# A change to a kernel

A Trainium2 kernel in raw Bass. Each change is traced through the code before it is run; then its result is given, and at the end why.

## The inputs

From the reference program:

~~~python
D_MODEL = 1024
BATCH = 1
SEQ = 512
DEPTH = 1
NSA_HEADS = 8
NSA_KV_GROUPS = 2
NSA_HEAD_DIM = 64
CMP_LEN = 32
CMP_STRIDE = 16
CMP_HIDDEN = 256
SEL_BLOCK = 64
SEL_TOPK = 16
WINDOW = 512
MLA_HEADS = 8
MLA_NOPE = 64
MLA_ROPE = 32
MLA_V = 64
MLA_Q_RANK = 384
MLA_KV_RANK = 256
ROPE_THETA = 10000.0
D_FF = 4 * D_MODEL
Q_BLOCK = 128
EPS = 1e-6
FORCE_BONUS = 1000.0
NSA_HG = NSA_HEADS // NSA_KV_GROUPS
NSA_Q_DIM = NSA_HEADS * NSA_HEAD_DIM
NSA_KV_DIM = NSA_KV_GROUPS * NSA_HEAD_DIM
IN_SPLITS = (NSA_Q_DIM, NSA_KV_DIM, NSA_KV_DIM, NSA_KV_DIM, NSA_KV_DIM, NSA_KV_DIM, NSA_KV_DIM,
             3 * NSA_HEADS, MLA_Q_RANK, MLA_KV_RANK, MLA_ROPE, D_MODEL, D_MODEL)
IN_DIM = sum(IN_SPLITS)
MIX_WIDTH = D_MODEL
M_HEADS = 4
M_HEAD_DIM = (MIX_WIDTH // 2) // M_HEADS
M_WIDTH = M_HEADS * M_HEAD_DIM
CONV_WIDTH = 4
CHUNK = 64
D_HEADS = 4
D_HEAD_DIM = (MIX_WIDTH // 2) // (2 * D_HEADS)
D_WIDTH = D_HEADS * 2 * D_HEAD_DIM
P_HEADS = 8
N_KEYS = 128
P_TOPK = 16
def setup_inputs(seed=0):
    out = dict(first_inputs(seed))
    for name, value in second_inputs(seed + 1).items():
        if name != "x":
            out[name + "_2"] = value
    return out
def setup_inputs(seed=0):
    import zlib
    import numpy as np
    out = dict(_drawn_inputs(seed))
    spreads = {}
    factors = {'b_ada': 3.286,
     'g_mix': 4.855,
     'pe_ck': 8.0,
     'w_ck1': 2.669,
     'pe_cv': 6.224,
     'g_cq': 8.0,
     'g_ckv': 8.0,
     'ada_b_2': 3.416,
     'norm1_g_2': 8.0,
     'conv_b_2': 25.184,
     'mlstm_norm_g_2': 8.0,
     'lambda_q1_2': 3.866,
     'lambda_k1_2': 3.61,
     'lambda_q2_2': 4.738,
     'lambda_k2_2': 4.072,
     'diff_norm_g_2': 8.0,
     'norm2_g_2': 8.0,
     'peer_w_query_2': 3.432,
     'peer_sub_keys_2': 3.425,
     'peer_u_2': 3.867,
     'peer_v_2': 3.453,
     'final_g_2': 8.416}
    for name, (base, spread) in spreads.items():
        noise = np.random.default_rng([zlib.crc32(name.encode()), seed]).standard_normal(out[name].shape)
        drawn = base * np.exp(spread * noise) if base else spread * noise
        out[name] = __import__('jax').numpy.asarray(drawn.astype(out[name].dtype))
    for name, factor in factors.items():
        out[name] = (out[name] * factor).astype(out[name].dtype)
    return out
~~~

## The kernel

This version passes the check below. Parts that the changes do not touch are left out, as marked.

~~~python
from contextlib import ExitStack
import numpy as np
import concourse.bass as bass
from concourse import mybir
ALU = mybir.AluOpType
ACT = mybir.ActivationFunctionType
AXX = mybir.AxisListType.X
F32 = mybir.dt.float32
U32 = mybir.dt.uint32
P = 128
D = 1024
S = 512
T = S // P
KD = D // P
# ... lines 15 to 17 left out
NH, NG, HG, DH = 8, 2, 4, 64
# ... lines 19 to 71 left out
PARAMS = [("c", 8), ("b_ada", 48), ("g_mix", 8), ("g_mlp", 8), ("g_cq", 3), ("g_ckv", 2), ("c2", 8),
          ("ada_b2", 48), ("n1g", 8), ("n2g", 8), ("convw", 32), ("convb", 8), ("mng", 4), ("dng", 1),
          ("ck2", 128), ("cv2", 128), ("pek", 16), ("pev", 16), ("gb_i", 1), ("gb_f", 1), ("g_final", 8), ("lam", 256), ("quad", 12), ("pick", 34), ("gsum", 64)]
# ... lines 75 to 85 left out
NORMS = [("x", 8), ("cq", 3), ("ckv", 2), ("mid", 8), ("fin", 16), ("n2", 8)]
SHIFTED = ["x", "mid", "fin", "n2"]
ROOTS_BEFORE = {_n: _i + (_i > 4) for _i, (_n, _w) in enumerate(NORMS)}
NORM0, _o = {}, 0
for _i, (_n, _w) in enumerate(NORMS):
    NORM0[_n] = (_o, _i)
    _o += _w
SUMMED = {"mid": 1, "fin": 2, "n2": 1}
STAT0, ADD0, _o, _a = {}, {}, 0, 0
for _n, _w in NORMS:
    STAT0[_n], ADD0[_n] = _o, _a
    _o += 2 * SUMMED[_n] if _n in SUMMED else _w
    _a += 6 * SUMMED.get(_n, 0)
def build(nc, ap, out):
    with ExitStack() as ctx:
# ... lines 101 to 104 left out
        PS = ctx.enter_context(nc.psum_tensor("PS", [P, 8, 512], F32))
        ring = [sb(f"ring{i}", [P, BLK]) for i in range(2)]
        xT = sb("xT", [P, KD, S])
        hT = sb("hT", [P, KD, S])
# ... lines 109 to 112 left out
        stat = sb("stat", [P, 2 * P])
        modc = sb("modc", [P, 48])
        modc2 = sb("modc2", [P, 48])
        scl = sb("scl", [P, 16])
# ... lines 117 to 129 left out
        def prow(name, a=0, b=None, rows=slice(0, P)):
            w = dict(PARAMS)[name]
            return prm[rows, PCOL[name] + a:PCOL[name] + (w if b is None else b)]
        def const(name, rows=slice(0, P)):
            return cst[rows, CCOL[name]:CCOL[name] + dict(CONSTS)[name]]
# ... lines 135 to 190 left out
        rows = [area(64 + 8 * j, 2 * D) for j in range(6)] + [ring[j // 2][:, (j % 2) * 2 * D:(j % 2 + 1) * 2 * D] for j in range(4)]
# ... lines 192 to 210 left out
        def small(a, n, rows=slice(0, P)):
            return smalls[rows, a:a + n]
# ... lines 213 to 239 left out
        nrm_sq, nrm_add, nrm_mm, nrm_ms, nrm_rt, nrm_inv, nrm_spread, nrm_h, nrm_sh = (
            sem(n) for n in ("nrm_sq", "nrm_added", "nrm_mm", "nrm_ms", "nrm_rt", "nrm_inv", "nrm_spread", "nrm_h", "nrm_shifted"))
# ... lines 242 to 264 left out
        def tile(i):
            return slice(i * P, (i + 1) * P)
        def bank(b, n=512, rows=slice(0, P)):
            return PS[rows, b, 0:n]
        def block_arrived(pe, n):
            pe.wait_ge(w_loaded[n % 2], 16 * (n // 2 + 1))
        def norm_act(act, name, src, n, dst=None, shift=None, ready=None, second=None, between=None):
            b, k = NORM0[name]
            parts = SUMMED.get(name, 0)
            if parts:
                act.wait_ge(nrm_mm, STAT0[name])
            for c in range(n):
                if ready is not None:
                    ready(c)
                if parts == 0:
                    if b + c >= 2:
                        act.wait_ge(nrm_mm, b + c - 1)
                    act.activation(sq[:, c % 2, :], src(c), ACT.Square).then_inc(nrm_sq, 1)
                for p in range(parts):
                    if c >= 2:
                        act.wait_ge(nrm_add, ADD0[name] + (c - 2) * parts + p + 1)
                    act.activation(sqsum[:, p, :] if c == 0 else sq[:, p, :], src(c), ACT.Square,
# ... lines 287 to 289 left out
            act.activation(stat[:, 0:m], stat[:, 0:m], ACT.Sqrt).then_inc(nrm_rt, 1)
            if between is not None:
                between()
            if shift is not None:
                for c in range(n):
                    act.wait_ge(nrm_h, b + c + 1)
                    act.activation(dst(c), dst(c), ACT.Identity, bias=shift(c)).then_inc(nrm_sh, 1)
        def norm_pe(pe, name, n):
            b, k = NORM0[name]
            if k:
                pe.wait_ge(nrm_ms, k)
            for c in range(n):
                pe.wait_ge(nrm_sq, b + c + 1)
                for q in range(4):
                    ins = pe.matmul(PS[32 * q:32 * q + 32, 7, 0:P], ones[:, 0:32], sq[:, c % 2, tile(q)],
                                    start=(c == 0), stop=(c == n - 1))
                ins.then_inc(nrm_mm, 1)
        def norm_pe_sums(pe, name):
            b, k = NORM0[name]
            parts = SUMMED[name]
            pe.wait_ge(nrm_ms, k)
            pe.wait_ge(nrm_add, ADD0[name] + 6 * parts)
            for p in range(parts):
                for q in range(4):
                    ins = pe.matmul(PS[32 * q:32 * q + 32, 7, tile(p)], ones[:, 0:32], sqsum[:, p, tile(q)],
                                    start=(p == 0), stop=False)
                ins.then_inc(nrm_mm, 1)
        def norm_pe_last(pe, name):
            b, k = NORM0[name]
            parts = SUMMED[name]
            for p in range(parts):
                pe.wait_ge(nrm_sq, b + 7 * parts + p + 1)
                for q in range(4):
# ... lines 323 to 334 stand in the diff
            b, parts = NORM0[name][0], SUMMED[name]
            for p in range(parts):
                dve.wait_ge(nrm_sq, b + c * parts + p + 1)
                if c >= 2:
                    dve.wait_ge(nrm_add, ADD0[name] + (c - 2) * parts + p + 1)
                dve.tensor_tensor(sqsum[:, p, :], sqsum[:, p, :], sq[:, p, :], ALU.add).then_inc(nrm_add, 1)
        def norm_inverse(dve, name, n):
            b, k = NORM0[name]
            dve.wait_ge(nrm_mm, STAT0[name] + (2 * SUMMED[name] if name in SUMMED else n))
            if b:
                dve.wait_ge(nrm_h, b)
            dve.tensor_scalar(stat[:, 0:P], bank(7, P), 1.0 / (n * P), EPS, ALU.mult, ALU.add).then_inc(nrm_ms, 1)
            dve.wait_ge(nrm_rt, k + 1)
            dve.reciprocal(stat[:, 0:P], stat[:, 0:P]).then_inc(nrm_inv, 1)
        def norm_apply(dve, name, src, n, dst, gain, between=None):
            dve.wait_ge(nrm_spread, ROOTS_BEFORE[name] + 1)
# ... lines 351 to 357 stand in the diff
            norm_apply(dve, name, src, n, dst, gain)
        def ada_buffer(n):
            return (adaw + adaw2)[n] if n < 4 else (adaw if n < 12 else adaw2)[n % 2]
        def ada_column(n):
            return 4 * ((n + 2) % 4)
        def ada_total(n):
            return adas[:, n % 4, :] if n < 12 else adas2[:, n - 12, :]
        def ada_sum(dve, own, n, vec):
            if n < 4:
                dve.wait_ge(ada_first[n], 16)
            else:
                dve.wait_ge(ada_loaded[n % 2], 16 * (n // 2 - 1))
            if n in (4, 5):
                dve.wait_ge(ada_taken, n - 3)
            if 6 <= n < 12:
                dve.wait_ge(ada_rowed, 1 if n < 8 else 2)
            count = 6 if n in (2, 3) else KD
            w = ada_buffer(n).rearrange("p (k m) -> p k m", k=KD)
            total = ada_total(n)
            own(dve.tensor_scalar(total, w[:, 0, :], vec(0), None, ALU.mult))
            for k in range(1, count):
                ins = dve.scalar_tensor_tensor(out=total, in0=w[:, k, :], scalar=vec(k), in1=total,
                                               op0=ALU.mult, op1=ALU.add)
                if k < count - 1:
                    own(ins)
            ins.then_inc(ada_summed, 1)
        def ada_last_parts(pe, n):
            pe.wait_ge(ada_first[n], 16)
            w = ada_buffer(n).rearrange("p (k m) -> p k m", k=KD)
            for k in range(6, KD):
                pe.matmul(PS[32 * (n - 2):32 * (n - 1), 4, :], prow("c", k, k + 1).to_broadcast([P, 32]), w[:, k, :],
                          start=(k == 6), stop=False)
        def ada_close(pe):
# ... lines 391 to 395 left out
            for m in range(4):
                ins = pe.matmul(PS[:, 6, m:8:4], adac[0:64, tile(m)], prow("quad")[0:64, 0:2], start=True, stop=True)
# ... lines 398 to 404 left out
        def ada_rows(pe, n0, row, last):
            pe.wait_ge(ada_summed, n0 + 4)
            for q in range(4):
                ins = pe.matmul(PS[32 * q:32 * q + 32, 4, :], prow("pick")[:, 2 - row:34 - row], ada_total(n0 + q),
                                start=(row == 0), stop=last)
            ins.then_inc(ada_rowed, 1)
        def ada_columns(pe, nth, src, dst, nrow):
            pe.wait_ge(ada_copied, nth)
            for m in range(4):
                ins = pe.matmul(dst[:, m:16 * nrow:4], src[:, tile(m)], prow("quad")[:, 0:4 * nrow], start=True, stop=True)
            ins.then_inc(ada_taken, 1)
        def ada_bias(dve, own, dst, c, done, sums, bias):
            dve.wait_ge(ada_taken, done)
            own(dve.tensor_tensor(dst[:, c], sums, bias[:, c], ALU.add))
        def chunk_pe(pe, name, j, lhs, rhs, dst=None, n=512, pre=None):
            if EV0[name] + j >= 2:
                pe.wait_ge(evac, EV0[name] + j - 1)
            o = bank(j % 2, n) if dst is None else dst
# ... lines 423 to 453 left out
        class Attention:
            def __init__(self, name, units, kind, probT):
                self.units, self.kind, self.name, self.probT = units, kind, name, probT
                self.last = [u for u in range(len(units)) if u + 1 == len(units) or units[u + 1]["tile"] != units[u]["tile"]]
# ... lines 458 to 463 left out
                self.banks_free = sem(f"{name}_banks_free")
# ... lines 465 to 469 left out
            def pe(self, pe):
                U = self.units
                for u in range(len(U) + 10):
# ... lines 473 to 479 left out
                    if 0 <= v < len(U):
# ... lines 481 to 483 left out
                        if v - 7 in self.last:
# ... lines 485 to 491 left out
                    if 0 <= v < len(U):
                        pe.wait_ge(self.copied, v + 1)
                        t = U[v]["tile"]
                        if t > 0 and (v - 1) in self.last:
                            pe.wait_ge(self.banks_free, t)
# ... lines 497 to 501 left out
                    if v in self.last:
# ... lines 503 to 508 left out
            def act(self, act):
                U = self.units
                for u in range(len(U) + 10):
                    if u - 9 in self.last and self.out_act is not None:
# ... lines 513 to 532 left out
                    if u - 6 in self.last and self.root is not None:
# ... lines 534 to 536 left out
            def dve(self, dve, own):
                U = self.units
                for u in range(len(U) + 10):
                    if u - 9 in self.last and self.out_dve is not None:
# ... lines 541 to 545 left out
                    if u - 5 in self.last:
# ... lines 547 to 563 left out
                    if u - 7 in self.last and self.finish_b is not None:
# ... lines 565 to 568 left out
        class Pairs:
            def __init__(self, name, pairs, probT, out):
                self.pairs, self.probT, self.out = pairs, probT, out
                self.last = [p for p in range(len(pairs)) if p + 1 == len(pairs) or pairs[p + 1]["tile"] != pairs[p]["tile"]]
# ... lines 573 to 580 left out
            def pe(self, pe):
                U = self.pairs
                for u in range(len(U) + 5):
# ... lines 584 to 602 left out
                    if 0 <= v < len(U):
                        t = U[v]["tile"]
                        pe.wait_ge(self.copied, 2 * v + 2)
                        if t > 0 and v - 1 in self.last:
# ... lines 607 to 611 left out
            def act(self, act):
                U = self.pairs
                for u in range(len(U) + 5):
# ... lines 615 to 627 left out
                    if v in self.last:
# ... lines 629 to 648 left out
        def pair_unit(t, q, k, bias, scale, v, o, gain, probT, opens, closes):
            n = (t + 1) * P
            def share(dve, own, m):
                own(dve.reciprocal(inv6[:, m:m + 1], rsum6[:, m:m + 1]))
                if gain is None:
                    return dve.tensor_scalar(soft[:, m, 0:n], soft[:, m, 0:n], inv6[:, m:m + 1], None, ALU.mult)
                return dve.tensor_scalar(soft[:, m, 0:n], soft[:, m, 0:n], inv6[:, m:m + 1], gain, ALU.mult, ALU.mult)
# ... lines 656 to 665 left out
        def nsa_pairs():
            U = []
            for t in range(T):
                def compressed(g, t=t):
# ... lines 670 to 672 left out
                    def weigh(dve, own, b, m):
# ... lines 674 to 678 left out
                        ins = dve.tensor_tensor(s3, s3, mx.unsqueeze(2).to_broadcast([P, HG, NC]), ALU.subtract)
                        return ins
                    def share(dve, own, m):
# ... lines 682 to 687 left out
                        ins = dve.tensor_tensor(e3, e3, cm.unsqueeze(2).to_broadcast([P, HG, NC]), ALU.mult)
# ... lines 689 to 698 left out
                for br in range(2):
                    for c in range(HG):
                        def head(g, br=br, c=c, t=t):
                            rows = slice(g * DH, (g + 1) * DH)
                            r = 24 * t + 8 * (br + 1) + HG * g + c
                            return pair_unit(
                                t, zT[rows, c, tile(t)], zT[rows, 4 + br, 0:(t + 1) * P],
                                alibi[:, HG * g + c, (T - 1 - t) * P:S], NSA_SCALE,
                                lambda kb: vtok[:, kb, br * P + g * DH:br * P + (g + 1) * DH],
                                PS[rows, 6, tile(c)], gtok[:, r:r + 1], probN, False, br == 1 and c == HG - 1)
# ... lines 709 to 721 left out
        class Differences:
            def __init__(self, units):
                self.units = units
                self.last = [u for u in range(len(units)) if u + 1 == len(units) or units[u + 1]["tile"] != units[u]["tile"]]
                self.scored, self.weighed, self.exped, self.mixed = (
                    sem(f"dif_{n}") for n in ("scored", "weighed", "exped", "mixed"))
                self.turned, self.copied, self.summed, self.banks_free = (
                    sem(f"dif_{n}") for n in ("turned", "copied", "summed", "banks_free"))
                self.ms_ready, self.root_ready, self.tok_ready, self.tok_turned, self.tok_out = (
                    sem(f"dif_{n}") for n in ("ms_ready", "root_ready", "tok_ready", "tok_turned", "tok_out"))
            def pe(self, pe):
                U = self.units
                for u in range(len(U) + 9):
                    if u < len(U):
# ... lines 736 to 738 left out
                        for p in range(2):
                            rows = slice(p * DH, (p + 1) * DH)
                            ins = pe.matmul(PS[:, 2 * (u % 2) + p, 0:n], dqk[rows, h, tile(t)], dqk[rows, 4 + h, 0:n],
# ... lines 742 to 753 left out
                    if 0 <= v < len(U):
                        h, t = U[v]["head"], U[v]["tile"]
                        pe.wait_ge(self.copied, v + 1)
                        if t > 0 and v - 1 in self.last:
                            pe.wait_ge(self.banks_free, t)
# ... lines 759 to 763 left out
                    if v in self.last:
# ... lines 765 to 771 left out
            def act(self, act):
                U = self.units
                for u in range(len(U) + 9):
# ... lines 775 to 780 left out
                            act.activation(soft[:, m, 0:n], soft[:, m, 0:n], ACT.Exp, scale=-1.0, bias=nmx6[:, m:m + 1],
                                           accum_out=rsum6[:, m:m + 1] if p else first_sum[:, own1:own1 + 1]).then_inc(self.exped, 1)
                    v = u - 2
                    if 0 <= v < len(U):
                        n = U[v]["keys"]
                        act.wait_ge(self.turned, v + 1)
                        if v >= 2:
                            act.wait_ge(self.summed, v - 1)
                        act.activation(probT2[:, v % 2, 0:n], bank(4, n), ACT.Copy).then_inc(self.copied, 1)
                    if u - 5 in self.last:
                        t = U[u - 5]["tile"]
                        act.wait_ge(self.ms_ready, t + 1)
                        act.activation(ss4[:, 0:4], ss4[:, 0:4], ACT.Sqrt).then_inc(self.root_ready, 1)
            def dve(self, dve, own):
                U = self.units
                for u in range(len(U) + 9):
                    if u - 8 in self.last:
                        t = U[u - 8]["tile"]
                        dve.wait_ge(self.tok_turned, t + 1)
                        dve.tensor_scalar(catT[:, MH:2 * MH, tile(t)], bank(7).rearrange("p (c t) -> p c t", c=4),
                                          prow("dng"), 1.0 - 0.2, ALU.mult, ALU.mult).then_inc(self.tok_out, 1)
                    self.fill_dve(dve, u)
                    if u - 4 in self.last:
                        t = U[u - 4]["tile"]
                        dve.wait_ge(self.summed, u - 3)
                        shares = first_sum[:, 4 * (t % 2):4 * (t % 2) + 4]
# ... lines 807 to 814 stand in the diff
                        if u >= 3:
                            dve.wait_ge(self.turned, u - 2)
                        for p in range(2):
                            m = 2 * (u % 3) + p
                            dve.tensor_tensor_reduce(soft[:, m, 0:n], PS[:, 2 * (u % 2) + p, 0:n], mask[:, (T - 1 - t) * P:S],
                                                     -NSA_SCALE, BIG, ALU.add, ALU.min, nmx6[:, m:m + 1]).then_inc(self.weighed, 1)
                    v = u - 1
                    if 0 <= v < len(U):
                        n, m = U[v]["keys"], 2 * (v % 3)
                        dve.wait_ge(self.exped, 2 * v + 2)
                        own1 = 4 * (U[v]["tile"] % 2) + U[v]["head"]
                        own(dve.reciprocal(inv6[:, m:m + 1], rsum6[:, m + 1:m + 2]))
                        own(dve.scalar_tensor_tensor(out=inv6[:, m + 1:m + 2], in0=inv6[:, m:m + 1], scalar=lamc[:, 7:8],
# ... lines 828 to 833 stand in the diff
                        own(dve.reciprocal(ss4[:, 0:4], ss4[:, 0:4]))
                        dve.tensor_tensor(heads(otok, MH), heads(otok, MH), per_head(ss4[:, 0:4], MH, P), ALU.mult)\
                           .then_inc(self.tok_ready, 1)
            fill_pe = fill_dve = None
        def mlstm_units():
            U = []
            for t in range(T):
                for h in range(MH):
                    n = (t + 1) * P
                    r = 24 * (t % 2) + h
                    def decay(act, b, h=h, t=t):
                        nm = tok8[:, 8 * t + h:8 * t + h + 1]
                        if t > 0:
                            act.activation(sneg[:, b, 0:t * P], abc[:, h, 0:t * P], ACT.Exp, bias=nm)
                        return act.activation(sneg[:, b, tile(t)], abcm[:, h, tile(t)], ACT.Exp, bias=nm)
                    U.append(dict(
                        tile=t, tcols=n, trows=P,
                        scores=lambda b, h=h, t=t, n=n: [(qk2[:, h, tile(t)], qk2[:, 4 + h, 0:n], PS[:, b, 0:n])],
                        exp=decay,
                        weigh=lambda dve, own, b, m, n=n, r=r: dve.tensor_tensor_reduce(
                            prob[:, m, 0:n], PS[:, b, 0:n], sneg[:, m, 0:n], float(P) ** -0.5, 0.0,
                            ALU.mult, ALU.add, rs[:, r:r + 1]),
                        turns=lambda b, m, t=t: [(PS[:, 2 + b, tile(kb)], prob[:, m, tile(kb)], P) for kb in range(t + 1)],
                        values=lambda b, h=h, t=t: [(PS[:, 4, tile(h)],
                                                     [(probT2[:, b, tile(kb)], mv[:, kb, tile(h)]) for kb in range(t + 1)])]))
            return U
        def per_head(a, n, w):
            return a.unsqueeze(2).to_broadcast([P, n, w])
# ... lines 862 to 867 left out
        def head_ms(dve, own, att):
            own(dve.tensor_tensor(otmp, otok, otok, ALU.mult))
            own(dve.tensor_reduce(ss4[:, 0:4], heads(otmp, MH), AXX, ALU.add))
            dve.tensor_scalar(ss4[:, 0:4], ss4[:, 0:4], 1.0 / P, EPS, ALU.mult, ALU.add).then_inc(att.ms_ready, 1)
        def mls_finish(dve, own, t):
# ... lines 873 to 878 left out
            ins.then_inc(mls.banks_free, 1)
            dve.wait_ge(mls.banks_free, t + 1)
            head_ms(dve, own, mls)
# ... lines 882 to 887 left out
        def mls_out(dve, own, t, b):
            for h in range(MH):
                ins = dve.scalar_tensor_tensor(out=catT[:, h, tile(t)], in0=PS[:, b, tile(h)], scalar=prow("mng", h, h + 1),
# ... lines 891 to 893 left out
        def gab_pe(pe, u):
            j, part = u // 2, u % 2
# ... lines 896 to 898 left out
            if part == 0:
# ... lines 900 to 904 left out
            for k in range(4 * part, 4 * part + 4):
                ins = pe.matmul(bank(7), w[:, k, tile(j % 4)], hT[:, k, :], start=(k == 0), stop=(k == KD - 1))
            if part == 1:
# ... lines 908 to 913 left out
        def on_pe_part(pe, u):
            j, part = u // 2, u % 2
            if j >= 8:
                return
            if part == 0:
# ... lines 919 to 923 left out
            for k in range(2 * part, 2 * part + 2):
                ins = pe.matmul(bank(7), w[:, k, tile(j)], onT[:, k, :], start=(k == 0), stop=(k == 3))
            if part == 1:
# ... lines 927 to 934 left out
        def in2b_pe(pe, u):
            j, part = u // 2, u % 2
# ... lines 937 to 939 left out
            if part == 0:
# ... lines 941 to 945 left out
            for k in range(4 * part, 4 * part + 4):
                lhs, rhs = (w[:, k, tile(j % 4)], hT[:, k, :]) if j < 8 else (hT[:, k, tile(j - 8)], w[:, k, :])
                ins = pe.matmul(bank(5 + j % 2), lhs, rhs, start=(k == 0), stop=(k == KD - 1))
            if part == 1:
# ... lines 950 to 956 left out
        def out2_pe(pe, u):
            for j, parts in enumerate(OUT2_AT):
                for part in range(2):
                    if parts[part] == u:
                        out2_part(pe, j, part)
        def out2_part(pe, j, part):
            g = BLOCK0["out2"] + j // 4
            if part == 0:
# ... lines 965 to 969 left out
            for k in range(2 * part, 2 * part + 2):
                ins = pe.matmul(bank(6), w[:, k, tile(j % 4)], catT[:, k, :], start=(k == 0), stop=(k == 3))
            if part == 1:
# ... lines 973 to 978 left out
        def take_out2(dve, j, products):
            return dve.scalar_tensor_tensor(out=xT[:, j, :], in0=products, scalar=modc2[:, 16 + j:17 + j],
                                            in1=xT[:, j, :], op0=ALU.mult, op1=ALU.add)
# ... lines 982 to 1012 left out
        def _(sp):
# ... lines 1014 to 1021 left out
            for half in range(2):
                cols = slice(half * D // 2, (half + 1) * D // 2)
# ... lines 1024 to 1027 left out
        def _(pe):
# ... lines 1029 to 1034 left out
            norm_spread_pe(pe, "x")
# ... lines 1036 to 1038 left out
            for n in range(4):
# ... lines 1040 to 1042 left out
                for m in range(4 if n < 3 else 2):
                    chunk_pe(pe, name, 4 * n + m, [w[:, k, tile(m)] for k in range(KD)], [hT[:, k, :] for k in range(KD)],
# ... lines 1045 to 1047 left out
            for t in range(T):
                chunk_pe(pe, name, 14 + t, [hT[:, k, tile(t)] for k in range(KD)],
# ... lines 1050 to 1052 left out
                if t == 1:
                    norm_spread_pe(pe, "cq")
                    norm_pe(pe, "ckv", 2)
                if t == 2:
# ... lines 1057 to 1061 left out
                    norm_spread_pe(pe, "ckv")
# ... lines 1063 to 1073 left out
            for r in range(2):
                q = slice(64 * r, 64 * r + 62)
# ... lines 1076 to 1080 left out
            for g in range(NG):
                for hc in range(2):
                    ins = pe.matmul(PS[g * DH:(g + 1) * DH, 0, 128:128 + NC], prow("ck2", hc * DH, (hc + 1) * DH),
# ... lines 1084 to 1086 left out
            for g in range(NG):
                for hc in range(2):
                    ins = pe.matmul(PS[0:NC, 1, 128 + g * DH:128 + (g + 1) * DH],
                                    hidv[:, hc * 62 + g * NC:hc * 62 + (g + 1) * NC],
                                    prow("cv2", hc * DH, (hc + 1) * DH), start=(hc == 0), stop=(hc == 1))
# ... lines 1092 to 1105 left out
                pe.wait_ge(lifted, 7 + c)
                chunk_pe(pe, "uq", 8 + c, [w[:, k, tile(c)] for k in range(2)], [ckvT[:, k, :] for k in range(2)])
            for t in range(T):
                chunk_pe(pe, "uq", 12 + t, [ckvT[:, k, tile(t)] for k in range(2)], [w[:, k, 512:1024] for k in range(2)],
                         dst=bank(4 + t % 2))
            passes(pe, "pe")
            pe.wait_ge(lifted, 12)
            pe.wait_ge(evac, EV0["uq"] + 12)
            mla.pe(pe)
            fence(pe, "pe")
            block_arrived(pe, BLOCK0["om"])
            w = ring[BLOCK0["om"] % 2][:, :].rearrange("p (k m) -> p k m", k=4)
            for m in range(8):
                chunk_pe(pe, "on", 8 + m, [w[:, k, tile(m)] for k in range(4)], [omT[:, k, :] for k in range(4)])
            layer_pe(pe, "out1", 2, KD, lambda k: yT[:, k, :], pre=lambda k: pe.wait_ge(y_tmp, k + 1),
                     after=lambda j: norm_pe_sums(pe, "mid") if j == KD - 1 else None)
            norm_pe_last(pe, "mid")
            norm_spread_pe(pe, "mid")
            layer_pe_loop(pe, "fc1", 8, KD, lambda k: hT[:, k, :], pre=lambda k: normed(pe, "mid", k))
            fence(pe, "pe")
            def after_fc2(j):
                if j == KD - 1:
                    norm_pe_sums(pe, "fin")
                if j in (3, 5, 6):
                    i = (3, 5, 6).index(j)
                    ada_rows(pe, 12 + 4 * i, i, i == 2)
# ... lines 1132 to 1143 stand in the diff
                                        start=(k % 2 == 0), stop=(k % 2 == 1))
                    ins.then_inc(gate_made, 1)
                g = BLOCK0[name] + n
                block_arrived(pe, g)
                w = ring[g % 2][:, :].rearrange("p (k m) -> p k m", k=KD)
                for m in range(4):
                    j = 4 * n + m + (4 * n + m > 8)
                    if j == 10:
                        pe.wait_ge(gate_parts, 1)
                        chunk_pe(pe, name, 9, [prow("gsum")], [zparts], dst=PS[0:64, 1, :])
                    if n == 2:
                        chunk_pe(pe, name, j, [hT[:, k, tile(m)] for k in range(KD)], [w[:, k, :] for k in range(KD)])
                    else:
                        chunk_pe(pe, name, j, [w[:, k, tile(m)] for k in range(KD)], [hT[:, k, :] for k in range(KD)],
                                 pre=(lambda k: normed(pe, "fin", k)) if j == 0 else None)
                    if j == 14:
                        pe.wait_ge(gr, 1)
                        for h in range(MH):
                            ins = pe.matmul(PS[:, 2 + h, :], const("sel", slice(0, 4))[:, tile(h)], grow[0:4, 4, :],
                                            start=True, stop=True)
                        ins.then_inc(gr_pe, 1)
                    if j == 15:
                        pe.wait_ge(gr_act, 3)
                        for t in range(T):
                            pe.transpose(PS[:, 6, 8 * t:8 * t + 4], grow[0:4, 6, tile(t)], ident[0:4, 0:4])
# ... lines 1169 to 1181 left out
            norm_spread_pe(pe, "n2")
# ... lines 1183 to 1186 left out
            def turn(src, t, half, b):
                for c in range(4):
                    ins = pe.transpose(PS[:, b, tile(c)], src[:, 4 * half + c, tile(t)], ident)
                return ins
            for i, (half, c) in enumerate(QUERIES):
# ... lines 1192 to 1195 left out
                chunk_pe(pe, "pq", i, [w[:, k, tile(c % 4)] for k in range(KD)],
                         [hT[:, k, 256 * half:256 * half + 256] for k in range(KD)], n=256,
# ... lines 1198 to 1205 left out
                if i == 1:
                    for b in range(2):
                        turn(hT, 0, b, 6 + b).then_inc(tt_pe, 1)
            pe.wait_ge(tt_ev, 2)
            for k in range(KD):
                ins = pe.matmul(PS[:, 6 + k // 4, tile(k % 4)], modc2[:, 40 + k:41 + k].to_broadcast([P, P]), ident,
# ... lines 1212 to 1218 left out
            def values(n0, n1):
                for n in range(n0, n1):
# ... lines 1221 to 1229 left out
                    for b in range(2):
                        ins = pe.matmul(bank(6 + b), diag[:, k % NDIAG, :], rows[slot_of(n)][:, D + b * 512:D + (b + 1) * 512],
# ... lines 1232 to 1235 left out
            for t in range(T):
# ... lines 1237 to 1240 left out
                if t + 1 < T:
                    for half in range(2):
                        ins = turn(hT, t + 1, half, half)
# ... lines 1244 to 1246 left out
                for half in range(2):
                    ins = turn(xT, t, half, half)
# ... lines 1249 to 1254 left out
        def _(act):
# ... lines 1256 to 1258 left out
            act.activation(scl[:, 8:16], prow("c2"), ACT.Silu).then_inc(silu_c, 1)
# ... lines 1260 to 1264 left out
            norm_act(act, "x", lambda c: xT[:, c, :], KD, lambda c: hT[:, c, :], lambda c: modc[:, c:c + 1],
# ... lines 1266 to 1268 left out
            for dst, src in ((alibi, ap["alibi"]), (biasc, ap["biasc"])):
                act.dma_start(dst, src).then_inc(tables, 16)
# ... lines 1271 to 1290 left out
            for r in range(2):
                q = slice(64 * r, 64 * r + 62)
# ... lines 1293 to 1312 left out
            norm_act(act, "mid", lambda c: xT[:, c, :], KD, lambda c: hT[:, c, :], lambda c: modc[:, 24 + c:25 + c],
# ... lines 1314 to 1320 left out
            norm_act(act, "fin", lambda c: xT[:, c, :], KD, lambda c: hT[:, c, :], lambda c: modc2[:, c:c + 1],
                     ready=lambda c: act.wait_ge(evac, EV0["fc2"] + c + 1), second=lambda c: prow("g_final", c, c + 1))
            n = "in2a"
            for j in range(17):
# ... lines 1325 to 1337 left out
                if 3 <= j < 11:
                    c = j - 3
                    act.wait_ge(cv_sum, c + 1)
                    act.activation(qk2[:, c, :], qk2[:, c, :], ACT.Silu, bias=prow("convb", c, c + 1))
# ... lines 1342 to 1362 left out
            norm_act(act, "n2", lambda c: xT[:, c, :], KD, lambda c: hT[:, c, :], lambda c: modc2[:, 24 + c:25 + c],
# ... lines 1364 to 1367 left out
            def gate_exps(head):
                t, s16 = head // PH, slice(PK * (head % PH), PK * (head % PH) + PK)
# ... lines 1370 to 1428 left out
        def _(dve):
# ... lines 1430 to 1432 left out
            for n in range(3):
                ada_sum(dve, own, n, lambda k: prow("c", k, k + 1))
            ada_bias(dve, own, modc, slice(8, 16), 2, PS[:, 5, 8:16], prow("b_ada"))
            own(dve.scalar_tensor_tensor(out=scl[:, 0:8], in0=modc[:, 8:16], scalar=1.0, in1=prow("g_mix"),
                                         op0=ALU.add, op1=ALU.mult))
            norm_inverse(dve, "x", KD)
            ada_sum(dve, own, 3, lambda k: prow("c", k, k + 1))
            def shift_columns():
                ada_bias(dve, own, modc, slice(0, 8), 3, PS[:, 6, 0:8], prow("b_ada"))
                dve.sem_inc(shift_ready, 1)
            norm_apply(dve, "x", lambda c: xT[:, c, :], KD, lambda c: hT[:, c, :], lambda c: scl[:, c:c + 1],
                       between=shift_columns)
            for n in range(4, 12):
                ada_sum(dve, own, n, lambda k: prow("c", k, k + 1))
            dve.wait_ge(evac, EV0["in1"] + 8)
            for r in range(2):
                src = zT[:, 6 + r, :]
                for g in range(NG):
                    dve.tensor_copy(stk[r][0:64, g, :], src[g * DH:(g + 1) * DH, :]).then_inc(c_stk, 1)
                    dve.tensor_copy(stk[r][64:128, g, 0:S - 1], src[g * DH:(g + 1) * DH, 1:S]).then_inc(c_stk, 1)
                dve.wait_ge(c_stk, 4 * r + 4)
                for a in range(2):
                    tok = stk[r].rearrange("p g (j s) -> p g j s", s=16)[:, :, a:a + NC, 0:16:2]
                    pos = prow("pek" if r == 0 else "pev", 8 * a, 8 * a + 8)
                    for g in range(NG):
                        ins = dve.tensor_tensor(win[r][:, 8 * a:8 * a + 8, g, :], tok[:, g, :, :].rearrange("p j b -> p b j"),
                                                pos.unsqueeze(2).to_broadcast([P, 8, NC]), ALU.add)
                    ins.then_inc(c_win, 1)
            rope_k, rope_s = slice(64, 96), slice(96, 128)
            def rotate(src, dst):
                own(dve.tensor_tensor(rt[rope_k, 0, :], src[rope_k, :], const("rope", rope_k), ALU.mult))
                own(dve.tensor_tensor(rt[rope_k, 1, :], src[rope_s, :], const("rope", rope_s), ALU.mult))
                return dve.tensor_tensor(dst, rt[rope_k, 0, :], rt[rope_k, 1, :], ALU.add)
            norm_dve(dve, "cq", lambda c: zT[:, 8 + c, :], 3, lambda c: cqT[:, c, :], lambda c: prow("g_cq", c, c + 1))
            norm_dve(dve, "ckv", lambda c: zT[:, 11 + c, :], 2, lambda c: ckvT[:, c, :], lambda c: prow("g_ckv", c, c + 1))
            fence(dve, "dve")
            own(rotate(zT[:, 13, :], krot[rope_k, :]))
            ada_bias(dve, own, modc, slice(16, 48), 4, PS[:, 1, 256:288], prow("b_ada"))
# ... lines 1471 to 1501 left out
            def residual(name, mod, gcol, norm, before=None, done=0):
                for j in range(8):
# ... lines 1504 to 1508 left out
                    dve.scalar_tensor_tensor(out=xT[:, j, :], in0=bank(j % 2), scalar=mod[:, gcol + j:gcol + j + 1],
                                             in1=xT[:, j, :], op0=ALU.mult, op1=ALU.add).then_inc(evac, 1)
            residual("out1", modc, 16, "mid")
            own(dve.scalar_tensor_tensor(out=scl[:, 0:8], in0=modc[:, 32:40], scalar=1.0, in1=prow("g_mlp"),
                                         op0=ALU.add, op1=ALU.mult))
            norm_dve(dve, "mid", lambda c: xT[:, c, :], KD, lambda c: hT[:, c, :], lambda c: scl[:, c:c + 1])
# ... lines 1515 to 1519 left out
                    dve.wait_ge(mm_done, i * 8 + (MM0["fc1"] + j + 1))
                    dve.wait_ge(fc_sq, i * 8 + (j + 1))
                    dve.tensor_scalar(rbuf[:, j % 2, :], bank(j % 2), 0.0, None, ALU.max).then_inc(evac, 1)
            fence(dve, "dve")
            def second_ada(j):
                if j < 6:
                    for n in (12 + 2 * j, 13 + 2 * j):
                        ada_sum(dve, own, n, lambda k: scl[:, 8 + k:9 + k])
                if j == 7:
                    dve.wait_ge(ada_rowed, 6)
                    dve.tensor_copy(adas2[:, 0, :], bank(4)).then_inc(ada_copied, 1)
            dve.wait_ge(silu_c, 1)
            residual("fc2", modc, 40, "fin", second_ada)
            ada_bias(dve, own, modc2, slice(0, 48), 5, PS[:, 5, 0:48], prow("ada_b2"))
            own(dve.scalar_tensor_tensor(out=scl[:, 0:8], in0=modc2[:, 8:16], scalar=1.0, in1=prow("n1g"),
                                         op0=ALU.add, op1=ALU.mult))
            own(dve.tensor_tensor(scl[:, 0:8], scl[:, 0:8], prow("g_final"), ALU.mult))
            b, k = NORM0["fin"]
            dve.wait_ge(nrm_mm, STAT0["fin"] + 4)
            dve.wait_ge(nrm_h, b)
            own.mark(dve.tensor_scalar(stat[:, P:2 * P], bank(7, P), EPS / D, EPS * EPS, ALU.mult, ALU.add))
            own(dve.tensor_scalar(stat[:, 0:P], bank(7, P), 1.0 / D, EPS, ALU.mult, ALU.add))
            dve.scalar_tensor_tensor(out=stat[:, P:2 * P], in0=PS[:, 7, P:2 * P], scalar=1.0 / D, in1=stat[:, P:2 * P],
                                     op0=ALU.mult, op1=ALU.add).then_inc(nrm_ms, 1)
            dve.wait_ge(nrm_rt, k + 1)
            for part in (1, 0):
# ... lines 1546 to 1557 stand in the diff
                dve.wait_ge(evac, EV0["in2a"] + c + 1)
                for j in range(4):
                    wj = prow("convw", 4 * c + j, 4 * c + j + 1)
                    src = uT[:, c, j:j + S]
                    if j == 0:
                        own(dve.tensor_scalar(qk2[:, c, :], src, wj, None, ALU.mult))
                    else:
                        ins = dve.scalar_tensor_tensor(out=qk2[:, c, :], in0=src, scalar=wj, in1=qk2[:, c, :],
                                                       op0=ALU.mult, op1=ALU.add)
                        if j < 3:
                            own(ins)
                ins.then_inc(cv_sum, 1)
            dve.wait_ge(evac, EV0["in2a"] + 10)
            f = slice(32, 36)
            own(dve.tensor_scalar(grow[f, 0, :], zG[f, :], prow("gb_f", rows=f), None, ALU.add))
            own(dve.tensor_scalar(grow[f, 1, :], grow[f, 0, :], -1.0, None, ALU.mult))
            own(dve.tensor_scalar(grow[f, 2, :], grow[f, 0, :], 0.0, None, ALU.min))
            dve.tensor_tensor(grow[f, 1, :], grow[f, 1, :], grow[f, 0, :], ALU.min).then_inc(gr_x, 1)
            dve.wait_ge(gr_act, 1)
            r4 = slice(0, 4)
            own(dve.tensor_tensor(grow[r4, 0, :], grow[f, 2, :], grow[f, 1, :], ALU.subtract))
            own(dve.memset(grow[r4, 1, :], 1.0))
            own(dve.tensor_tensor_scan(grow[r4, 2, :], grow[r4, 1, :], grow[r4, 0, :], 0.0, ALU.mult, ALU.add))
            own(dve.scalar_tensor_tensor(out=grow[r4, 4, :], in0=zG[r4, :], scalar=prow("gb_i", rows=r4), in1=grow[r4, 2, :],
                                         op0=ALU.add, op1=ALU.subtract))
            own(dve.memset(grow[r4, 1, :], 0.0))
            own(dve.tensor_tensor_scan(grow[r4, 5, :], grow[r4, 4, :], grow[r4, 1, :], 0.0, ALU.max, ALU.add))
            dve.tensor_tensor(grow[r4, 3, :], grow[r4, 2, :], grow[r4, 5, :], ALU.add).then_inc(gr, 1)
            for a in range(2):
                own(dve.tensor_tensor_reduce(otmp[:, 0:64], prow("lam", 128 * a, 128 * a + 64), prow("lam", 128 * a + 64, 128 * a + 128),
# ... lines 1588 to 1593 left out
            for h in range(MH):
                own(dve.tensor_tensor(abcm[:, h, :].rearrange("p (t s) -> p t s", t=T), abc[:, h, :].rearrange("p (t s) -> p t s", t=T),
                                      mask[:, 3 * P:].unsqueeze(1).to_broadcast([P, T, P]), ALU.add))
# ... lines 1597 to 1602 left out
            own(dve.scalar_tensor_tensor(out=scl[:, 0:8], in0=modc2[:, 32:40], scalar=1.0, in1=prow("n2g"),
                                         op0=ALU.add, op1=ALU.mult))
            norm_dve(dve, "n2", lambda c: xT[:, c, :], KD, lambda c: hT[:, c, :], lambda c: scl[:, c:c + 1])
            def top16(src, val, idx):
                own(dve.max(val[:, 0:8], src))
                own(dve.max_index(idx[:, 0:8], val[:, 0:8], src))
                own(dve.match_replace(src, val[:, 0:8], src, -3e38))
                own(dve.max(val[:, 8:16], src))
                own(dve.max_index(idx[:, 8:16], val[:, 8:16], src))
# ... lines 1612 to 1631 left out
            def pick_pairs(t, h):
                own(dve.tensor_tensor(cand.rearrange("p (a b) -> p a b", a=PK),
                                      tkv[:, 2 * h, :].unsqueeze(2).to_broadcast([P, PK, PK]),
                                      tkv[:, 2 * h + 1, :].unsqueeze(1).to_broadcast([P, PK, PK]), ALU.add))
                s16 = slice(PK * h, PK * h + PK)
                top16(cand, fval[:, s16], fpos[:, s16])
                dve.tensor_tensor(gate[:, t, s16], fval[:, s16], fval[:, PK * h:PK * h + 1].to_broadcast([P, PK]), ALU.subtract)\
                   .then_inc(pk_mx, 1)
            def pick_experts(t, h):
                s16 = slice(PK * h, PK * h + PK)
# ... lines 1642 to 1645 left out
                own(dve.tensor_tensor(oneh, fpf.unsqueeze(3).to_broadcast([P, 2, PK, PK]),
                                      const("iota").unsqueeze(1).unsqueeze(1).to_broadcast([P, 2, PK, PK]), ALU.is_equal))
                own(dve.tensor_tensor(oneh, oneh, tkf.unsqueeze(2).to_broadcast([P, 2, PK, PK]), ALU.mult))
# ... lines 1649 to 1653 left out
            def pick_gates(t, h):
                s16 = slice(PK * h, PK * h + PK)
# ... lines 1656 to 1660 left out
            def dot(n):
                t, e = n // NSLOT, n % NSLOT
                u = rows[slot_of(n)][:, 0:D]
# ... lines 1664 to 1667 left out
            def value(n):
                t, e = n // NSLOT, n % NSLOT
                k, v, a = DVE_BEFORE[n], rows[slot_of(n)][:, D:2 * D], acc[t % 2]
# ... lines 1671 to 1679 left out
            def last(t, step):
# ... lines 1681 to 1696 left out
                if step == 4:
# ... lines 1698 to 1701 left out
                    for cols in (slice(0, D),) if t < T - 1 else (slice(0, D // 2), slice(D // 2, D)):
# ... lines 1703 to 1707 left out
            for n in range(NPICK):
# ... lines 1709 to 1718 left out
                if t > 0 and e in LAST_AT:
                    last(t - 1, LAST_AT.index(e))
# ... lines 1721 to 1723 left out
            for step in range(5):
                last(T - 1, step)
        @block.gpsimd
        def _(pool):
            for n in range(4):
                if n == 2:
                    pool.dma_start(xT[:, :, :], ap["xT"]).then_inc(x_loaded, 16)
# ... lines 1731 to 1740 left out
            for n in range(NPICK):
# ... lines 1742 to 1751 left out
                pool.indirect_dma_start(rows[j], None, ap["peer_uv"],
                                        bass.IndirectOffsetOnAxis(ap=eidx[:, t, e:e + 1], axis=0)).then_inc(landed[j], 16)
def lay_out(inp):
    f32 = np.float32
    w = {k: np.asarray(v) for k, v in inp.items()}
    w = {k: (v[0] if k not in ("g_final", "final_g_2") else v) for k, v in w.items()}
# ... lines 1758 to 1796 left out
    def rows(v, at):
# ... lines 1798 to 1801 left out
    quad = np.zeros((P, 12), f32)
    for i in range(3):
        quad[[i, 32 + i, 64 + i, 96 + i], 4 * i + np.arange(4)] = 1.0
# ... lines 1805 to 1807 left out
    for i in range(4):
        for part in range(4):
            gsum[32 * part + i, i] = gsum[32 * part + 4 + i, 32 + i] = 1.0
    params = dict(
        quad=quad, pick=pick, gsum=gsum,
# ... lines 1813 to 1818 left out
        gb_i=rows(w["mlstm_gate_b_2"][:4], 0), gb_f=rows(w["mlstm_gate_b_2"][4:], 32),
        g_final=cols(w["g_final"]), lam=np.broadcast_to(lam, (P, 256)))
    return {
        "wstream": np.stack(stream), "ada": np.stack(ada), "params": np.concatenate([params[n] for n, _ in PARAMS], axis=1),
        "xT": w["x"].T.reshape(KD, P, S).transpose(1, 0, 2), "fgrow": np.broadcast_to(w["final_g_2"], (P, D)),
# ... lines 1824 to 1856 left out
~~~

## The check

Each version is built for the chip and then run in the instruction-level simulator with its race detector on. The run must end, and the outputs must be finite and agree with the reference within bounds. A version can fail by a data race, a semaphore race, a deadlock, NaN or inf, wrong values, a read of memory that it has not written, or a refusal by the build. The simulator fills memory that was never written with NaN and refuses most reads of bytes that still belong to an earlier tile.

## Change 1, to the kernel above

~~~diff
--- before.py
+++ after.py
@@ -323,12 +323,21 @@
                     ins = pe.matmul(PS[32 * q:32 * q + 32, 7, tile(p)], ones[:, 0:32], sq[:, p, tile(q)],
                                     start=False, stop=(p == parts - 1))
                 ins.then_inc(nrm_mm, 1)
-        def norm_spread_pe(pe, name, b=2, part=0, nth=0):
+        def norm_spread_pe(pe, name, part=0, nth=0):
             pe.wait_ge(nrm_inv, ROOTS_BEFORE[name] + nth + 1)
             for q in range(4):
-                ins = pe.matmul(PS[:, b, tile(q)], prow("quad")[:, q:q + 1].to_broadcast([P, P]), stat[:, tile(part)],
-                                start=True, stop=True)
+                if name in SUMMED:
+                    rows = slice(32 * q, 32 * q + 32)
+                    ins = pe.matmul(PS[:, 2 + q, tile(nth)], prow("quad", q, q + 1, rows=rows).to_broadcast([32, P]),
+                                    stat[rows, tile(part)], start=True, stop=True)
+                else:
+                    ins = pe.matmul(PS[:, 2, tile(q)], prow("quad")[:, q:q + 1].to_broadcast([P, P]), stat[:, tile(part)],
+                                    start=True, stop=True)
             ins.then_inc(nrm_spread, 1)
+        def quarters(a):
+            return a.rearrange("p (q t) -> p q t", q=4)
+        def spread(name, nth=0):
+            return PS[:, 2:6, tile(nth)] if name in SUMMED else quarters(bank(2))
         def normed(pe, name, c):
             pe.wait_ge(nrm_sh, KD * SHIFTED.index(name) + c + 1)
         def norm_add(dve, name, c):
@@ -351,7 +360,7 @@
             for c in range(n):
                 if between is not None and c == 4:
                     between()
-                dve.scalar_tensor_tensor(out=dst(c), in0=src(c), scalar=gain(c), in1=bank(2),
+                dve.scalar_tensor_tensor(out=quarters(dst(c)), in0=quarters(src(c)), scalar=gain(c), in1=spread(name),
                                          op0=ALU.mult, op1=ALU.mult).then_inc(nrm_h, 1)
         def norm_dve(dve, name, src, n, dst, gain):
             norm_inverse(dve, name, n)
@@ -807,8 +816,6 @@
                         own(dve.reciprocal(shares, shares))
                         dve.tensor_tensor(heads(otok, MH), heads(bank(5), MH), per_head(shares, MH, P), ALU.mult)\
                            .then_inc(self.banks_free, 1)
-                        dve.wait_ge(self.banks_free, t + 1)
-                        head_ms(dve, own, self)
                     if u < len(U):
                         n, t = U[u]["keys"], U[u]["tile"]
                         dve.wait_ge(self.scored, u + 1)
@@ -828,6 +835,9 @@
                                                      in1=first_sum[:, own1:own1 + 1], op0=ALU.mult, op1=ALU.mult))
                         dve.scalar_tensor_tensor(out=soft[:, m, 0:n], in0=soft[:, m + 1, 0:n], scalar=inv6[:, m + 1:m + 2],
                                                  in1=soft[:, m, 0:n], op0=ALU.mult, op1=ALU.add).then_inc(self.mixed, 1)
+                    if u - 4 in self.last:
+                        dve.wait_ge(self.banks_free, U[u - 4]["tile"] + 1)
+                        head_ms(dve, own, self)
                     if u - 6 in self.last:
                         t = U[u - 6]["tile"]
                         dve.wait_ge(self.root_ready, t + 1)
@@ -1132,12 +1142,13 @@
             layer_pe(pe, "fc2", 8, 32, lambda k: aT[:, k, :], after=after_fc2)
             ada_columns(pe, 3, adas2[:, 0, :], PS[:, 5, 0:48], 3)
             norm_pe_last(pe, "fin")
-            norm_spread_pe(pe, "fin", 2, 1, 0)
-            norm_spread_pe(pe, "fin", 3, 0, 1)
+            norm_spread_pe(pe, "fin", 1, 0)
+            norm_spread_pe(pe, "fin", 0, 1)
             name = "in2a"
             for n in range(4):
                 if n == 2:
                     pe.wait_ge(wg_loaded, 16)
+                    pe.wait_ge(nrm_h, NORM0["fin"][0] + 2 * KD)
                     for k in (0, 2, 4, 6, 1, 3, 5, 7):
                         part = slice(32 * (k // 2), 32 * (k // 2) + 32)
                         ins = pe.matmul(PS[part, 2, :], wgate[:, 32 * k:32 * k + 32], hT[:, k, :],
@@ -1546,12 +1557,14 @@
                 dve.reciprocal(stat[:, tile(part)], stat[:, tile(part)]).then_inc(nrm_inv, 1)
             dve.wait_ge(nrm_spread, ROOTS_BEFORE["fin"] + 1)
             for c in range(KD):
-                dve.scalar_tensor_tensor(out=hT[:, c, :], in0=xT[:, c, :], scalar=scl[:, c:c + 1], in1=bank(2),
+                dve.scalar_tensor_tensor(out=quarters(hT[:, c, :]), in0=quarters(xT[:, c, :]), scalar=scl[:, c:c + 1],
+                                         in1=spread("fin"),
                                          op0=ALU.mult, op1=ALU.mult).then_inc(nrm_h, 1)
             dve.wait_ge(nrm_spread, ROOTS_BEFORE["fin"] + 2)
             dve.wait_ge(nrm_h, b + KD)
             for c in range(KD):
-                dve.scalar_tensor_tensor(out=xT[:, c, :], in0=xT[:, c, :], scalar=prow("g_final", c, c + 1), in1=bank(3),
+                dve.scalar_tensor_tensor(out=quarters(xT[:, c, :]), in0=quarters(xT[:, c, :]), scalar=prow("g_final", c, c + 1),
+                                         in1=spread("fin", 1),
                                          op0=ALU.mult, op1=ALU.mult).then_inc(nrm_h, 1)
             own(dve.memset(uT[:, :, 0:3], 0.0))
             for c in range(8):
~~~

### Trace

1. The diff, hunk by hunk.
 - `norm_spread_pe`: loses parameter `b`. For names in `SUMMED` (mid, fin, n2) it writes `PS[:, 2 + q, tile(nth)]` from 32-row operands. New helpers are `quarters` and `spread`.
 - `norm_apply`: 3-D views, `in1=spread(name)`.
 - `Differences.dve`: two hunks move the `banks_free` wait and `head_ms` to after the mixing operations of the same trip.
 - PE fin: calls become `(1, 0)` and `(0, 1)`; the gate matmuls gain a wait on `nrm_h`.
 - DVE fin: both applies read `spread("fin")` and `spread("fin", 1)`.

2. Values of the new spread. `quad[[i, 32 + i, 64 + i, 96 + i], 4 * i + np.arange(4)] = 1.0` gives, for i=0, a one at row 32q in column q. For q=2, `rows` is 64..95, the stationary operand is column 2 of those rows broadcast to [32, 128], and the moving operand is `stat[64:96, tile(part)]`, [32, 128]. The product is stat row 64 on all 128 partitions, the same number that the old full-height selection gave. Both operands start at partition 64, a legal row-tile start. The output is 128 fp32 columns inside one bank. `prow(name, a, b, rows)` accepts the call. Values agree.

3. Are row tiles q=0..3 a hazard among themselves? The Trainium skill's PSUM page says that different row tiles must not access one bank at the same time. Here q goes to bank 2+q, so 2, 3, 4, 5 are all distinct within one call. Between the two fin calls, q=0 of the second writes bank 2 and q=3 of the first writes bank 5. Same-bank pairs have the same row tile, so those stay in order.

4. Shapes for the apply. `PS[:, 2:6, tile(0)]` is [128, 4, 128] with a step of 512 between quarters. `quarters(dst)` is [128, 4, 128] with a step of 128. Quarter q matches token tile q. One PSUM input and two SBUF-side tensors are legal for VectorE. The non-summed norms keep `quarters(bank(2))`, which covers the same 512 elements as before.

5. Who else holds banks 3, 4 and 5 when the summed spreads write them?
 - mid: out1 uses `bank(j % 2)`, banks 0 and 1. The spread waits on `nrm_inv`, which DVE raises after its earlier work. fc1 uses banks 0 and 1.
 - fin: `ada_columns(pe, 3, ..., PS[:, 5, 0:48], 3)` fills bank 5 columns 0..47, and the spread's q=3 overwrites columns 0..127. DVE reads them in `ada_bias(dve, own, modc2, slice(0, 48), 5, PS[:, 5, 0:48], ...)`, ahead of the `scl` operations that use modc2 and of the reciprocals that raise `nrm_inv`. The spread waits for those, so bank 5 is read first. Bank 4 is copied out by `dve.tensor_copy(adas2[:, 0, :], bank(4))` earlier still.
 - n2: the preceding section's code is partly left out; DVE's `nrm_inv` again follows its own reads.
 No conflict is shown here.

6. The gate wait. `NORM0["fin"][0]` is 8+3+2+8=21, and 21 + 16 = 37. `nrm_h` stands at 21 after x, cq, ckv and mid, then gains 8 and 8, making 37. DVE makes these increments before its first wait on `EV0["in2a"]`, needing only `nrm_spread` from PE instructions issued earlier. The wait ends, and bank 2 is free for the gates. The later `PS[:, 2 + h, :]` at j=14 comes after it on PE.

7. Moved `head_ms`. Let the last unit of tile 0 be u=3. On trip 7 DVE now weighs unit 7, mixes unit 6, then waits `banks_free` ≥ 1, raised on the same trip, and raises `ms_ready`. ACT waits for `ms_ready` on its trip 8, after its exps of trip 6, which is all that DVE's mix of unit 6 needs (`exped` ≥ 14). No cycle results. `otok` is scaled in place at u=9 (`u - 6`) after `root_ready` and overwritten with new values only at a later tile's trip. At the end, `range(len(U) + 9)` still covers len+3. The move closes.

8. The fin pair under overlap. Old: the first spread wrote bank 2 and the second bank 3. New: both write banks 2..5, nth=0 in columns 0..127 and nth=1 in columns 128..255. Can PE write the second half while DVE reads the first?
 - PE, second call: `pe.wait_ge(nrm_inv, ROOTS_BEFORE[name] + nth + 1)`. `ROOTS_BEFORE["fin"]` is 4 (index 4, 4 > 4 false), so the wait is for 6.
 - DVE: `for part in (1, 0)` raises `nrm_inv` to 5 and then to 6, both before any apply.
 - DVE then waits `nrm_spread` ≥ 5, the first spread only, and starts eight reads of `PS[:, 2:6, 0:128]`.
 The second spread's increment (to 6) is waited for only after those eight reads, at `dve.wait_ge(nrm_spread, ROOTS_BEFORE["fin"] + 2)`. PE has no wait on `nrm_h` before the second spread; the new wait at 37 stands at n == 2, later.

9. Does anything else order the pair? The first reciprocal lets PE do spread one while DVE works on the second reciprocal. When that completes, PE is released for spread two at the very point where DVE needs only `nrm_spread` ≥ 5 to begin reading. So the PE writes to banks 2, 3, 4, 5 on all partitions and the DVE reads of the same four banks on all partitions are unordered and likely to coincide. The bytes are disjoint, columns 128..255 against 0..127, but the PSUM page states that disjoint columns do not help: two engines in one bank and quadrant collide, and it asks for guarding by bank. With the earlier banks 2 and 3, those accesses stayed apart.

10. Weighing. Spread values, shapes, bank reuse by ada, the gate wait and the `head_ms` move all close. What remains is the second fin spread against the first fin apply, in shared banks with no semaphore between them. No printed line orders it, and the release points make overlap the usual schedule. The remaining doubt is whether the detector judges by bank or by byte; the check's conflicts are expected to include the bank case. The forecast is a PSUM bank conflict reported as a data race.

Verdict before the run: it fails with a data race (chance of passing: 22 in 100).

### Result

The version failed with a data race.

~~~text
PsumBankConflict: PSUM bank conflict (core 0): PE WRITE(PS) and the earlier DVE READ(PS) both use PSUM bank 2, partitions 0-31, and nothing orders them: the earlier instruction is DVE instruction #857 and engine PE is only synchronized with DVE instructions through #849.
Prior Instruction I-10392 : DVE TensorScalarPtr out=[dt.float32@hT_set+3584:[[4096, 128], [1, 512]]] in=[dt.float32@xT_set+3584:[[4096, 128], [1, 512]], dt.float32@scl_set+7:[[16, 128], [1, 1]], dt.float32@PS_set+1024:[[4096, 128], [512, 4], [1, 128]]] op0=AluOpType.mult reverse0=False op1=AluOpType.mult reverse1=False apply_transpose=False is_tensor_scalar_addr=False is_scalar_tensor_tensor=True is_tensor_tensor_scan=False negate_second_output=False  update:S[nrm_h]++1
Current Instruction I-2330 :  PE Matmult wait:S[nrm_inv]>=6 out=[dt.float32@PS_set+1152:[[4096, 128], [1, 128]]] in=[dt.float32@stat_set:[[256, 32], [1, 128]], dt.float32@prm_set+748:[[858, 32], [0, 128]]] start_tensor_calc=True stop_tensor_calc=True tile_size=(32, 128) tile_position=(0, 0) 
~~~

## Trying a fix

Steps 8 and 9 found this: PE's I-2330, past nrm_inv>=6, writes PS_set+1152 while DVE's I-10392, the `hT` apply for c=7, reads PS_set+1024, both bank 2. The second fin spread must wait for nrm_h 21 + 8 = 29; that keeps the new layout.

~~~diff
--- before.py
+++ after.py
@@ -1144,4 +1144,5 @@
             norm_pe_last(pe, "fin")
             norm_spread_pe(pe, "fin", 1, 0)
+            pe.wait_ge(nrm_h, NORM0["fin"][0] + KD)
             norm_spread_pe(pe, "fin", 0, 1)
             name = "in2a"
~~~

The wait for 29 ends when the eighth read of the first half is complete, and DVE needs only the first spread to get there, so no cycle forms. Increments 30 to 37 follow the second spread. The gate wait at 37 still guards bank 2. The remaining risk is another bank conflict behind this one, for example around the mid or n2 spread, whose neighbouring lines are partly left out, or in the moved `head_ms`. Chance of passing: 86 in 100.

The patched version passed the check.

The run confirms that the added wait removes the bank conflict and that no second fault shows in the simulator; the patched version was not run on a chip. The patch cures the fault by making PE's second fin spread wait for DVE's first eight applies. All of the change stays, but that spread can no longer overlap those applies. Names such as mid and n2 have one spread each, so no other printed pair needs this wait.

## Why change 1 failed

The rule that decides the case is in the message and in the Trainium skill's PSUM page: guard by bank and quadrant, not by address. Before the change the two fin spreads had a bank each, 2 and 3, so PE could fill one while DVE read the other without a semaphore. By that page a TensorE write overlapping a VectorE read in one bank and quadrant raises `PSUM_COLLISION`, and the read mostly gets wrong data, even at disjoint columns.

The trace in hindsight. The forecast was right. Steps 8 and 9 decided it, with the missing wait and the bank rule. The result settles step 10's doubt: the detector judges by bank, since columns 0 to 127 and 128 to 255 are disjoint.

Step 6 holds in its total of 37 and in the order of the increments before the first wait on `EV0["in2a"]`.

Step 5 rested partly on left-out lines for n2; the passing run reported no conflict there.

To carry over. When a change puts two PSUM results into the same bank and quadrant, even at different columns, check that one engine's accesses to the first are ordered against another engine's accesses to the second. Here that means that TensorE's second group of writes waits for VectorE's reads of the first.
